# A change to a kernel

A Trainium2 kernel in raw Bass. Each change is traced through the code before it is run; then its result is given, and at the end why.

## The inputs

From the reference program:

~~~python
D_MODEL = 1024
BATCH = 1
SEQ = 512
DEPTH = 1
HEAD_DIM = 64
N_SB = 4
N_MOBA = 4
N_FOX = 4
N_DSA = 4
BRANCH_W = 4 * HEAD_DIM
N_BRANCH = 4
Q_BLOCK = 128
MOBA_BLOCK = 256
MOBA_TOPK = 3
MOBA_Q_CHUNK = 32
DSA_TOPK = 256
IDX_HEADS = 8
IDX_DIM = 32
T5_BUCKETS = 32
T5_MAX_DIST = 128
D_FF = 2816
CONV_W = 3
RMS_EPS = 1e-6
NEG_BIG = -1e30
IN_SIZES = (
    [BRANCH_W] * 3
    + [BRANCH_W] * 3
    + [BRANCH_W] * 3 + [N_FOX]
    + [BRANCH_W, HEAD_DIM, HEAD_DIM]
    + [IDX_HEADS * IDX_DIM, IDX_DIM, IDX_HEADS]
)
P_IN = int(sum(IN_SIZES))
IN_SPLITS = tuple(int(v) for v in np.cumsum(IN_SIZES)[:-1])
DEPTH_2 = 2
MIX_WIDTH = D_MODEL
N_GROUPS = 4
GROUP_WIDTH = MIX_WIDTH // N_GROUPS
EPS = 1e-6
ROPE_THETA = 10000.0
MLA_HEADS = 4
MLA_NOPE = 64
MLA_ROPE = 32
MLA_V = GROUP_WIDTH // MLA_HEADS
MLA_Q_LORA = 256
MLA_KV_LORA = 128
ATTN_BLOCK = 128
SG_HEADS = 4
SG_CHUNK = 128
SG_HALF = GROUP_WIDTH
HG_HEADS = 4
HG_KEY = 128
HG_VAL = GROUP_WIDTH // HG_HEADS
RET_QK = 64
def setup_inputs(seed=0):
    out = dict(first_inputs(seed))
    for name, value in second_inputs(seed + 1).items():
        if name != "x":
            out[name + "_2"] = value
    return out
def setup_inputs(seed=0):
    import zlib
    import numpy as np
    out = dict(_drawn_inputs(seed))
    spreads = {}
    factors = {}
    for name, (base, spread) in spreads.items():
        noise = np.random.default_rng([zlib.crc32(name.encode()), seed]).standard_normal(out[name].shape)
        drawn = base * np.exp(spread * noise) if base else spread * noise
        out[name] = __import__('jax').numpy.asarray(drawn.astype(out[name].dtype))
    for name, factor in factors.items():
        out[name] = (out[name] * factor).astype(out[name].dtype)
    return out
~~~

## The kernel

This version passes the check below. Parts that the changes do not touch are left out, as marked.

~~~python
import itertools
from contextlib import ExitStack
import numpy as np
import concourse.bass as bass
from concourse import mybir
F32 = mybir.dt.float32
F32R = mybir.dt.float32r
BF16 = mybir.dt.bfloat16
U8 = mybir.dt.uint8
I32 = mybir.dt.int32
ACT = mybir.ActivationFunctionType
ALU = mybir.AluOpType
# ... lines 13 to 21 left out
NH = 4
# ... lines 23 to 35 left out
UNIT_LEVELS = len(LEVELS) + 2
A_COLS = dict(sbq=0, sbk=256, sbv=512, mbq=768, mbk=1024, mbv=1280, fxq=1536, fxk=1792, fxv=2048,
              fxf=2304, dsq=2308, dsk=2564, dsv=2628, ixq=2692, ixk=2948, ixw=2980)
B_COLS = dict(cq=0, ckv=256, zu=416, zv=672, hq=928, hf=1440, hi=1952, hg=2208,
# ... lines 40 to 43 left out
STEPS = NH // 2 * UNIT_LEVELS
FILL = [4, 3, 4, 3, 4, 3, 4, 3, 4, 2, 2, 2, 1, 0]
LATENT = 100
TURNED_FIRST = (1, 9, 13)
BY_BANKS = ("uv", "sbq", "sbk", "sbv", "mbq", "mbk", "mbv", "fxv", "fxq", "fxk", "dsq", "ix", "gate",
            "hf", "hq", "cq", "hi", "rq", "rv", "rk", "zu", "zv", "rg", "hg")
# ... lines 50 to 158 left out
    def at(self, *what):
        known = self.book.known
        if known is None:
            return self.sem, 1
        name, n = known.marks[what]
        return self.book.sems[name], n
    def last(self):
        return self.sem, self.n
def program(nc, x, out, k, scratch, book):
# ... lines 168 to 204 left out
    def area(n, at=None):
# ... lines 206 to 244 left out
    def operand(at, n=DC):
# ... lines 246 to 278 left out
    hi = area(1024).rearrange("p (i d) -> p i d", i=TT)
# ... lines 280 to 298 left out
    gnt = chunks(area(1024))
    qtmp = area(512)
    assert spot[0] <= top, (spot[0], top)
    assert hT.shape == gnt.shape
# ... lines 303 to 322 left out
    SC, PT, OB = bank[4:6], bank[6], bank[7]
# ... lines 324 to 330 left out
    T = Engine(book, book.sems["tensor_done"], "tensor_done")
# ... lines 332 to 347 left out
    done_at = {}
# ... lines 349 to 352 left out
    def _(sp):
# ... lines 354 to 438 left out
        for l in range(LAYERS):
# ... lines 440 to 459 left out
            slab(w, B_COLS["hi"])
# ... lines 461 to 514 left out
    def _(pe):
# ... lines 516 to 635 left out
        def grains_fm(key, rhs, ring=2):
            s = slab_start(key, False, ring, True)
            last = len(rhs) - 1
            for b in range(2):
# ... lines 640 to 654 left out
                (done_at if b else done0_at)[key] = now[0]
                yield "end" if b else None
        def grains_tm(key, rhs, ring=2):
# ... lines 658 to 662 left out
            for tiles in ((0, 2), (1, 3)):
# ... lines 664 to 679 left out
                if tiles[0] == 1:
# ... lines 681 to 685 left out
                    done_at[key] = now[0]
# ... lines 687 to 707 left out
        def attention(tag, score, value, between, begun, behind):
# ... lines 709 to 716 left out
            for u in range(NH * TT):
# ... lines 718 to 722 left out
                for j in range(i + 1):
                    ins = pe.transpose(PT[:, j * P:j * P + P], p[:, j * P:j * P + P], ident)
# ... lines 725 to 732 left out
        def attentions(runs, between, start):
# ... lines 734 to 749 left out
            for v in range(len(runs) * n):
# ... lines 751 to 757 left out
                for j in range(i + 1):
                    ins = pe.transpose(PT[:, j * P:j * P + P], p[:, j * P:j * P + P], ident)
# ... lines 760 to 930 left out
        places = (SC[0], SC[1], PT, OB)
# ... lines 932 to 963 left out
        def ffn(tag, rhs, after, far, between=lambda q, kk: None):
            for n in range(FC):
                gemm_fm((tag, "up", n), rhs, after if n == 0 else None, wide=True)
                if n == 0:
                    squares(after, PT)
# ... lines 969 to 1019 left out
        for l in range(LAYERS):
            def rank_one(tag):
                pe.wait_ge(*T.at("rstd", tag, 0))
                for i in range(TT):
                    ins = pe.matmul(PT[:, i:i + 1], hrstd[:, i * P:i * P + P], ident[:, 0:1], start=True, stop=True)
# ... lines 1025 to 1027 left out
            squares(f"lm{l}", PT)
# ... lines 1029 to 1033 left out
            def key_rotation():
# ... lines 1035 to 1038 left out
                done_at["rot", 2, l] = now[0]
                yield "end"
            def query_rotation():
# ... lines 1042 to 1046 left out
                done_at["rot", 0, l] = now[0]
                yield "end"
            q_in = parts(op_hi, op_lo, 2)
            def latent_queries():
# ... lines 1051 to 1057 left out
                done_at["uq", 0, l] = now[0]
                yield "end"
            def rope_queries():
# ... lines 1061 to 1063 left out
                done_at["uq", 1, l] = now[0]
                yield "end"
            kv_in = parts(op_hi[:, 2:, :], op_lo[:, 2:, :], 1)
            def latent_keys():
# ... lines 1068 to 1072 left out
                done_at["uk", l] = now[0]
                yield "end"
            def latent_values():
# ... lines 1076 to 1078 left out
                done_at["uv", l] = now[0]
# ... lines 1080 to 1104 left out
            stream = itertools.chain(
                grains_tm(("hi", l), xk), key_rotation(), grains_fm(("hq", 1, l), xk),
                grains_fm(("rq", l), xk), grains_tm(("rv", l), xk), grains_fm(("rk", l), xk),
                latent_queries(), rope_queries(), latent_keys(), query_rotation(), latent_values(),
                grains_fm(("zu", l), xk, 1),
                grains_tm(("zv", l), xk, 1), grains_fm(("rg", l), xk, 1), grains_fm(("hg", l), xk, 1))
            stop, due = [], [0]
            def fill(n, ends=1):
                due[0] += n
                while due[0] > 0 and stop.count(now[0]) < ends:
                    due[0] -= 1
                    if next(stream, None) == "end":
                        stop.append(now[0])
            def level(n):
                c, lv = divmod(n, UNIT_LEVELS)
                if lv < DIAGONAL:
                    pe.wait_ge(*T.at("lvl_k", c, lv, l))
                for x in range(2):
                    hh = 2 * c + x
                    if n:
                        pe.wait_ge(*T.at("lvl_used", n - 1, x, l))
                    kk, qq = (hK[:, x, :], hQ[:, x, :]) if lv < DIAGONAL else (hk[:, hh, :], hq[:, hh, :])
                    for i in range(TT):
                        a, b = i * P, i * P + P
                        if lv == 0:
                            ins = pe.matmul(SC[x][0:64, a + 64:b], kk[:, a:a + 64], qq[:, a + 64:b], start=True, stop=True)
                        else:
                            for t in (a, a + 64):
                                ins = pe.matmul(SC[x][t - a:t - a + 64, t:t + 64], kk[:, t:t + 64], qq[:, t:t + 64],
                                                start=True, stop=True)
                    ins.then_inc(*T.up("lvl", n, x, l))
            def keys_turned(hh):
                pe.wait_ge(*T.at("kd", hh, l))
                if hh:
                    pe.wait_ge(*T.at("states", hh - 1, l))
                else:
                    pe.wait_ge(*T.at("rcol_in", l))
                for j in range(TT - 1):
                    ins = pe.transpose(PT[:, j * P:j * P + P], kd[:, j * P:j * P + P], ident)
                ins.then_inc(*T.up("kd_turned", hh, l))
            def key_values(hh):
                if hh == 0:
                    pe.wait_ge(*T.at("evac", "hi", l))
                pe.wait_ge(*T.at("kdT", hh, l))
                for j in range(TT - 1):
                    ins = pe.matmul(PT[:, j * HD:j * HD + HD], kdT[:, j * P:j * P + P], hi[:, j, hh * HD:hh * HD + HD],
                                    start=True, stop=True)
                ins.then_inc(*T.up("key_values", hh, l))
            def recurrence_out(c):
                if c == 0:
                    pe.wait_ge(*T.at("ms_read", f"kv{l}"))
                else:
                    pe.wait_ge(*T.at("gin", "h", 0, l))
                pe.wait_ge(*T.at("states", 2 * c + 1, l))
                for lv, x in itertools.product((2, UNIT_LEVELS - 1), range(2)):
                    pe.wait_ge(*T.at("lvl_used", c * UNIT_LEVELS + lv, x, l))
                for i in range(TT):
                    t = slice(i * P, i * P + P)
                    for x in range(2):
                        hh = 2 * c + x
                        ins = pe.matmul(OB[x * HD:x * HD + HD, t], hi[:, i, hh * HD:hh * HD + HD], scT[:, x, t], start=True,
                                        stop=(i == 0))
                    for x in range(2) if i else ():
                        ins = pe.matmul(OB[x * HD:x * HD + HD, t], hstate[:, x, i - 1, :], qd[:, x, t], start=False,
                                        stop=True)
                ins.then_inc(*T.up("hg_pv", c, l))
            def mean_square(tag, c, psum, src):
                pe.wait_ge(*T.at("gsq", tag, c, l))
                pe.matmul(psum[:, :], C("group"), src, start=True, stop=True).then_inc(*T.up("gms", tag, c, l))
# ... lines 1174 to 1184 stand in the diff
                    pe.wait_ge(*T.at("ms_read", f"q{l}"))
# ... lines 1186 to 1195 stand in the diff
                mean_square("h", 1, OB, gnt[:, 0, :])
                pe.wait_ge(*T.at("ms_read", "h", 0, l))
            def ret_swaps(n0):
                for n in (n0, n0 + 1):
                    src = (rk, rq)[n // 2][:, n % 2, :]
                    if n == 2:
                        pe.wait_ge(*T.at("ret_keys", l))
                    pe.matmul(bank[2 + n % 2][:, :], C("swap"), src, start=True, stop=True)\
                        .then_inc(*T.up("ret_swap", n, l))
            def score_mla(o, hh, i):
                if hh < 2 and i == 0:
                    pe.wait_ge(*T.at("lvl_used", STEPS - 1, hh, l))
                qk(o, qh[hh][0:MLA_D, :], kh[hh][0:MLA_D, :], i)
                return diagonal(o, i, "causal")
            def chunk(i):
                return slice(i * P, i * P + P)
            def ret_turn():
                for c in range(2):
                    pe.wait_ge(*T.at("ret_rot", c, l))
                    for j in range(TT - 1):
                        ins = pe.transpose(bank[2 + c][:, chunk(j)], rk[:, c, chunk(j)], ident)
                    ins.then_inc(*T.up("ret_turned", c, l))
            def ret_states():
                pe.wait_ge(*T.at("ret_rot", 2, l))
                for c, j, r in itertools.product(range(2), range(TT - 1), (0, HD)):
                        hh = 2 * c + r // HD
                        a = (hh // 2 * 3 + j) * HD
                        ins = pe.matmul(bank[2][r:r + HD, a:a + HD], gnr[hh // 2][:, j * P + r:j * P + r + HD],
                                        rv[:, j, hh * HD:hh * HD + HD], start=True, stop=True)
                ins.then_inc(*T.up("ret_states", l))
            def ret_score(hh):
                if hh == 0:
                    pe.wait_ge(*T.at("sgwT", l))
                if hh:
                    pe.wait_ge(*T.at("ret_w", hh - 1, l))
                for i in range(TT):
                    ins = pe.matmul(bank[3][:, chunk(i)], heads(rk, hh)[:, chunk(i)], heads(rq, hh)[:, chunk(i)],
                                    start=True, stop=True)
                ins.then_inc(*T.up("ret_score", hh, l))
            def ret_out(*heads_of):
                if heads_of[0] == 0:
                    pe.wait_ge(*T.at("rqd", l))
                if heads_of[0] == 2:
                    pe.wait_ge(*T.at("gout", "r", 0, l))
                pe.wait_ge(*T.at("ret_w", heads_of[-1], l))
                for i in range(TT):
                    for hh in heads_of:
                        r = hh % 2 * HD
                        ins = pe.matmul(bank[2][r:r + HD, chunk(i)], rv[:, i, hh * HD:hh * HD + HD],
                                        rw[:, hh % 2, chunk(i)], start=True, stop=(i == 0))
                    for hh in heads_of if i else ():
                        r = hh % 2 * HD
                        ins = pe.matmul(bank[2][r:r + HD, chunk(i)], ret_state[r:r + HD, hh // 2, i - 1, :],
                                        rqd[r:r + HD, hh // 2, chunk(i)], start=False, stop=True)
                ins.then_inc(*T.up("ret_pv", heads_of[-1], l))
            def centred(c):
                pe.wait_ge(*T.at("gin", "r", c, l))
                pe.matmul(bank[2][:, :], R("centre"), gnr[0], start=True, stop=True).then_inc(*T.up("centred", c, l))
            grains = {0: 2, 1: 2, 2: 2, 3: 2, 4: 2, 5: 1, 6: 2, 7: 2, 8: 1, 9: 2, 10: 1, 11: 1}
            new_tile = (2, 5, 8)
            lout_in = [lout_operand(i) for i in range(DC)]
            lout_first = fm_steps((f"lout{l}", 0), lout_in, f"lout{l}", LOUT_ORDER, True, 2)
            def between(u):
                now[0] = LATENT + u
                if u >= 14:
                    if u == 14:
                        turn[0] = 1
                    pe.wait_ge(*T.at("score_used", f"ml{l}", u))
# ... lines 1264 to 1270 left out
                if u == 13:
                    pe.wait_ge(*T.at("evac", "sgm", 1, l))
                    mean_square("r", 1, bank[3], gnr[1])
                if u not in new_tile and u in grains:
                    fill(1)
# ... lines 1276 to 1288 left out
                if u == 8:
                    pe.wait_ge(*T.at("ret_w", 3, l))
                    mean_square("r", 0, bank[3], gnr[1])
# ... lines 1292 to 1297 left out
            def behind_values(u):
                fill(grains.get(u, 0) - (u not in new_tile and u in grains))
# ... lines 1300 to 1306 left out
            assert done_at["hg", l] == LATENT + 11, done_at
# ... lines 1308 to 1318 left out
            def out_turn(c):
# ... lines 1320 to 1322 left out
                for i in range(TT):
                    ins = pe.transpose((PT, OB)[c % 2][:, i * P:i * P + P], scaled[:, c % 4, i * P:i * P + P], ident)
# ... lines 1325 to 1349 left out
            def gate_apart(key):
                pe.wait_ge(*T.at("ms_read", f"pl{l}", 0))
                pair_of[key] = 3
                for b, psum in enumerate((PT, OB)):
                    ins = products(psum[:, :], piece_cols(), yk)
                    piece_used(ins, *(("gemm", *key) if b else ("gemm0", *key)))
            for j in range(4):
# ... lines 1357 to 1362 left out
                if j == 0:
                    squares(f"pl{l}", PT)
# ... lines 1365 to 1394 left out
    def _(act):
# ... lines 1396 to 1412 left out
        def normed_input(tag, after, c, gain, dst, first_gain=None):
# ... lines 1414 to 1440 left out
        def attention(tag, between, begun, ahead):
# ... lines 1442 to 1450 left out
            for u in range(NH * TT):
# ... lines 1452 to 1457 left out
                act.activation(lprobT[:, u % 2, 0:n], PT[:, 0:n], ACT.Copy).then_inc(*A.up("probT", tag, u))
# ... lines 1459 to 1466 left out
        def attentions(tags, between):
# ... lines 1468 to 1476 left out
            for v in range(len(tags) * m):
# ... lines 1478 to 1482 left out
                act.activation(probT[:, u % 2, 0:n], PT[:, 0:n], ACT.Copy).then_inc(*A.up("probT", tag, u))
# ... lines 1484 to 1525 left out
        def stick_breaking():
# ... lines 1527 to 1539 left out
            for u in range(NH * TT):
# ... lines 1541 to 1548 left out
                act.activation(probT[:, u % 2, 0:n], PT[:, 0:n], ACT.Copy).then_inc(*A.up("probT", "sb", u))
# ... lines 1550 to 1592 left out
        for n in range(24):
# ... lines 1594 to 1598 left out
            act.activation(soft[:, n % 2, 0:w], (SC[0], SC[1], PT, OB)[m][:, 0:w], ACT.Relu)\
# ... lines 1600 to 1621 left out
        def ffn(tag, after, far, between=lambda n: None):
            root(PT[:, :], "ms", after, 0)
# ... lines 1624 to 1632 left out
        def conv_ffn():
            root(PT[:, :], "ms", "ffn", 0)
# ... lines 1635 to 1658 left out
        for l in range(LAYERS):
# ... lines 1660 to 1662 left out
            root(PT[:, :], "ms", f"lm{l}", 0)
# ... lines 1664 to 1677 left out
            def head_exps(hh):
# ... lines 1679 to 1687 left out
                if hh >= 2:
                    act.wait_ge(*A.at("states", hh - 2, l))
                act.activation(dend[:, hh % 2, :], ends, ACT.Exp).then_inc(*A.up("head_exp", hh, l))
            def rows_in(name, dst, f=ACT.Copy, tiles=range(TT)):
                s = evac_start((name, l))
                for i in tiles:
                    act.activation(dst[:, i, :], bank[2 * s + i // 2][:, i % 2 * 256:i % 2 * 256 + 256], f,
                                   scale=rcol[:, i:i + 1])\
                        .then_inc(*A.up(*(() if i % 2 == 0 else ("evac", name, l) if i == TT - 1 else ("evac0", name, l))))
# ... lines 1697 to 1709 left out
            def latent_in(n):
                if done_at["uq", 0, l] == n:
                    s = evac_start(("uq", 0, l))
                    act.wait_ge(*A.at("lvl", UNIT_LEVELS - 1, 1, l))
                    for hh in range(NH):
                        ins = act.activation(qh[hh][0:HD, :], bank[2 * s + hh // 2][hh % 2 * HD:hh % 2 * HD + HD, :],
                                             ACT.Copy, scale=MLA_D ** -0.5)
                        ins.then_inc(*A.up(*(("evac", "uq", 0, l) if hh == 3 else ())))
                if done_at["rot", 0, l] == n:
                    s = evac_start(("rot", 0, l))
                    for hh in range(NH):
                        ins = act.activation(qh[hh][HD:MLA_D, :], bank[2 * s][32 * hh:32 * hh + 32, :], ACT.Copy,
                                             scale=MLA_D ** -0.5)
                        ins.then_inc(*A.up(*(("evac", "rot", 0, l) if hh == 3 else ())))
                if done_at["uk", l] == n:
                    s = evac_start(("uk", l))
                    for hh in range(NH):
                        ins = act.activation(kh[hh][0:HD, :], bank[2 * s + hh // 2][hh % 2 * HD:hh % 2 * HD + HD, :],
                                             ACT.Copy)
                        ins.then_inc(*A.up(*(("evac", "uk", l) if hh == 3 else ())))
                if done_at["uv", l] == n:
                    copy_pair(("uv", l), [a.rearrange("p i d -> p (i d)") for a in mv])
            def group_square(tag, c, dst, src):
                act.activation(dst, src, ACT.Square).then_inc(*A.up("gsq", tag, c, l))
            sigmoids(0)
            ln_exp()
            keys(0)
            logs(0)
            act.wait_ge(*A.at("rcol", l))
            act.activation(rcol[:, :], PT[:, 0:TT], ACT.Copy).then_inc(*A.up("rcol_in", l))
            sigmoids(1)
            ln_exp()
            keys(1)
            head_exps(0)
            act.wait_ge(*A.at("rcol_in", l))
            def exps(n):
                c, lv = divmod(n, UNIT_LEVELS)
                if lv == QUAD:
                    act.wait_ge(*A.at("lvl_d", c, lv, l))
                    act.wait_ge(*A.at("lvl", n - 1, 1, l))
                    act.activation(hQ[:, :, :], hE[:, :, :], ACT.Exp).then_inc(*A.up())
                    act.activation(hK[:, :, :], hE[:, :, :], ACT.Exp, scale=-1.0).then_inc(*A.up("lvl_e", c, lv, l))
                if lv == 0:
                    act.wait_ge(*A.at("summed", 2 * c + 1, l))
                    if c:
                        act.wait_ge(*A.at("lvl_k", c - 1, QUAD - 1, l))
                        act.wait_ge(*A.at("lvl_e", c - 1, QUAD, l))
                    m = LEVELS[0]
                    ends = hS[:, 2 * c:2 * c + 2, :].rearrange("p x (n m) -> p x n m", n=TT)[:, :, :, m - 1]
                    act.activation(minus_ends.rearrange("p (x n) -> p x n", x=2), ends, ACT.Copy, scale=-1.0)\
                        .then_inc(*A.up("minus_ends", c, l))
                    for x, i in itertools.product(range(2), range(TT)):
                        t = slice(i * P, i * P + m)
                        act.activation(hE[:, x, t], hS[:, 2 * c + x, t], ACT.Exp, scale=-1.0,
                                       bias=hS[:, 2 * c + x, i * P + m - 1:i * P + m]).then_inc(*A.up())
                    act.wait_ge(*A.at("minus_ends", c, l))
                    for x, i in itertools.product(range(2), range(TT)):
                        t, n4 = slice(i * P + m, i * P + P), x * TT + i
                        act.activation(hE[:, x, t], hS[:, 2 * c + x, t], ACT.Exp, bias=minus_ends[:, n4:n4 + 1])\
                            .then_inc(*A.up(*(("lvl_e", c, lv, l) if n4 == 2 * TT - 1 else ())))
                elif lv < QUAD:
                    act.wait_ge(*A.at("lvl_d", c, lv, l))
                    e = hE.rearrange("p x (n two m) -> p (x n) two m", two=2, m=LEVELS[lv])
                    act.activation(e[:, :, 0, :], e[:, :, 0, :], ACT.Exp, scale=-1.0).then_inc(*A.up())
                    act.activation(e[:, :, 1, :], e[:, :, 1, :], ACT.Exp).then_inc(*A.up("lvl_e", c, lv, l))
            def keys_kept(hh):
                act.wait_ge(*A.at("kd_turned", hh, l))
                act.activation(kdT, PT[:, 0:3 * P], ACT.Copy).then_inc(*A.up("kdT", hh, l))
            exps(0)
            for n in range(STEPS):
# ... lines 1780 to 1785 stand in the diff
                    act.wait_ge(*A.at("evac", "rot", 2, l))
                    act.wait_ge(*A.at("lvl", UNIT_LEVELS - 1, 1, l))
# ... lines 1788 to 1795 stand in the diff
                    logs(1)
                if n == 1:
                    act.wait_ge(*A.at("evac", "ckv", l))
                    for i, t in enumerate((gnt[:, 1, :], qtmp)):
                        act.activation(t, cq[:, i, :], ACT.Square).then_inc(*A.up("sq", f"q{l}", i))
                    act.activation(gnt[:, 0, :], ckv, ACT.Square).then_inc(*A.up("sq", f"kv{l}", 0))
                if n == 2:
                    root(OB[:, :], "ms", f"q{l}")
                if n == 4:
                    root(OB[:, :], "ms", f"kv{l}", log=hn[:, 0, :], y=hn[:, 1, :])
                if n == 7:
                    first_parts(f"q{l}", two(cq), op_hi)
                if n == 8:
                    first_parts(f"kv{l}", [ckv], op_hi[:, 2:, :])
                if done_at["hi", l] == n - 1:
# ... lines 1811 to 1817 stand in the diff
                    act.wait_ge(*A.last())
                    group_square("h", 0, gnt[:, 0, :], hn[:, 0, :])
            latent_in(STEPS - 1)
            root(PT[:, :], "gms", "h", 0, l)
            def begun():
                act.wait_ge(*A.at("hg_pv", 1, l))
                act.activation(hn[:, 1, :], OB[:, :], ACT.Copy).then_inc(*A.up("gin", "h", 1, l))
                act.wait_ge(*A.last())
                group_square("h", 1, gnt[:, 0, :], hn[:, 1, :])
            def gelu_or_silu(name, dst, f):
                act.wait_ge(*A.at("evac", name, l))
                for c in range(2):
                    act.activation(dst[:, c, :], dst[:, c, :], f).then_inc(*A.up(*((name, l) if c else ())))
            def lout_first(i):
                if i == 3:
                    act.wait_ge(*A.at("score", f"ml{l}", NH * TT - 2))
                src = (cq, zu, hgate, rgate)[i // 2][:, i % 2, :]
                act.activation(lout_operand(i)[0], src, ACT.Copy).then_inc(*A.up("xh", f"lout{l}", i))
            def ahead(u):
                if done_at["zv", l] == LATENT + u - 1:
                    rows_in("zv", zv, tiles=range(2))
            def between(u):
                if u == 0:
                    root(OB[:, :], "gms", "h", 1, l, y=gnt[:, 1, :])
                if done_at["zv", l] == LATENT + u - 1:
                    rows_in("zv", zv, tiles=range(2, TT))
                    act.wait_ge(*A.last())
                    for i in (0, 2):
                        a = zv[:, i:i + 2, :]
                        act.activation(a, a, other_table(ACT.Gelu)).then_inc(*A.up(*(("zv", l) if i else ())))
                    gelu_or_silu("zu", zu, ACT.Gelu)
                    ln_exp()
                if u == 1:
                    for c in range(2):
                        act.wait_ge(*A.at("ret_turned", c, l))
                        for hh in (2 * c, 2 * c + 1):
                            r = hh % 2 * HD
                            views = [a[:, 0:3 * P].rearrange("p (j q) -> p j q", j=3)[:, :, r:r + HD]
                                     for a in (gnr[c], bank[2 + c])]
                            act.activation(views[0], views[1], ACT.Copy, scale=R("key", hh, 1))\
                                .then_inc(*A.up(*(("ret_keys", l) if hh == 3 else ())))
                if u in (6, 10):
                    act.wait_ge(*A.at("ret_pv", 1 if u == 6 else 3, l))
                    act.activation(gnr[0], bank[2][:, :], ACT.Copy).then_inc(*A.up("gin", "r", u // 10, l))
                if u in (7, 11):
                    act.wait_ge(*A.at("centred", u // 11, l))
                    group_square("r", u // 11, gnr[1], bank[2][:, :])
                if u in (12, 13):
                    i = u - 10
                    act.wait_ge(*A.at("sg_out", i - 2, l))
                    lout_first(i)
                if u in (8, 13):
                    root(bank[3][:, :], "gms", "r", u // 13, l)
                if u == 8:
                    act.wait_ge(*A.at("sgvar", l))
                    act.activation(sgst[:, :, 3], sgst[:, :, 1], ACT.Ln, bias=eps[:, 0:1]).then_inc(*A.up())
                    act.wait_ge(*A.last())
                    act.activation(sgst[:, :, 3], sgst[:, :, 3], ACT.Exp, scale=-0.5).then_inc(*A.up("sgroot", l))
                if done_at["rg", l] == LATENT + u - 1:
                    gelu_or_silu("rg", rgate, other_table(ACT.Silu))
                    ln_exp()
                if u == 15:
                    gelu_or_silu("hg", hgate, other_table(ACT.Silu))
                if u == 9:
                    act.wait_ge(*A.at("gout", "r", 0, l))
                    for i in (6, 0):
                        lout_first(i)
            attention(f"ml{l}", between, begun, ahead)
            act.wait_ge(*A.at("gout", "r", 1, l))
# ... lines 1887 to 1902 left out
            root(PT[:, :], "ms", f"pl{l}", 0)
            def out_row(c):
                act.wait_ge(*A.at("out_turned", c))
                act.activation(outrow[:, :, c * P:c * P + P],
                               (PT, OB)[c % 2][:, :].rearrange("p (i d) -> p i d", i=TT), ACT.Copy)\
# ... lines 1908 to 1975 left out
    def _(v):
# ... lines 1977 to 2275 left out
        def normed_rest(tag, c, gain, hi, lo):
            v.wait_ge(*V.at("xh", tag, c))
            last()
            stt(lo[:, c, :], h[:, c, :], gain[:, c:c + 1], hi[:, c, :].bitcast(F32), ALU.mult, ALU.subtract,
# ... lines 2280 to 2301 left out
        def proj(tag, then, gain, hi, lo):
            for j in range(4):
                for c in slab_added(tag, (), 1.0, j):
                    normed_rest(then, c, gain, hi, lo)
                    summed(then, c)
        def down(tag, scale, then, gain, hi, lo, stats=1, between=lambda q: None):
            for q in range(4):
# ... lines 2309 to 2311 left out
                for c in (2 * q, 2 * q + 1):
                    normed_rest(then, c, gain, hi, lo)
# ... lines 2314 to 2316 left out
        def hidden_rest(tag, n, far, a):
            hi, lo = hidden_at(n, far)
            v.wait_ge(*V.at("hh", tag, n))
            tt(lo, a, hi.bitcast(F32), ALU.subtract, "hidden", tag, n)
        r = nrm[:, 1, :]
        def gated(tag, after, far, between=lambda n: None):
            if after == "fin1":
                r1, v2 = total[:, 0, :], total[:, 1, :]
                rstd(PT[:, :], (after, 0), r1)
# ... lines 2326 to 2332 left out
            else:
                rstd(PT[:, :], (after, 0))
# ... lines 2335 to 2344 left out
        def conv_up():
            v.memset(padded[:, :, 0:2], 0.0).then_inc(*V.up())
            rstd(PT[:, :], ("ffn", 0))
# ... lines 2348 to 2410 left out
        for l in range(LAYERS):
# ... lines 2412 to 2418 left out
            rstd(PT[:, :], (f"lm{l}", 0), hrstd)
# ... lines 2420 to 2434 left out
            def sums(hh):
                v.wait_ge(*V.at("logf", hh, l))
                for i in range(TT):
                    f = hS[:, hh, i * P:i * P + P]
                    v.tensor_tensor_scan(f, f, f, 0.0, ALU.add, ALU.bypass)\
                        .then_inc(*V.up(*(("summed", hh, l) if i == TT - 1 else ())))
            def carried(hh):
                v.wait_ge(*V.at("head_exp", hh, l))
                if hh:
                    v.wait_ge(*V.at("kd_turned", hh - 1, l))
                if hh >= 2:
                    v.wait_ge(*V.at("hg_pv", 0, l))
                last()
                tt(qd[:, hh % 2, :], hq[:, hh, :], hT[:, 1, :], ALU.mult)
                tt(kd, hk[:, hh, :], hT[:, 0, :], ALU.mult, "kd", hh, l)
            def states(hh):
                v.wait_ge(*V.at("key_values", hh, l))
                made = PT[:, 0:3 * HD].rearrange("p (j d) -> p j d", j=3)
                v.tensor_copy(hstate[:, hh % 2, 0, :], made[:, 0, :]).then_inc(*V.up())
                for j in (1, 2):
                    last()
                    stt(hstate[:, hh % 2, j, :], hstate[:, hh % 2, j - 1, :], dend[:, hh % 2, j:j + 1], made[:, j, :],
                        ALU.mult, ALU.add, *(("states", hh, l) if j == 2 else ()))
# ... lines 2458 to 2472 left out
                c, lv = divmod(n, UNIT_LEVELS)
                v.wait_ge(*V.at("lvl_e", c, lv, l))
                if n:
                    v.wait_ge(*V.at("lvl", n - 1, 1, l))
                last()
                if lv == QUAD:
                    tt(hQ[:, :, :], hQ[:, :, :], hq[:, 2 * c:2 * c + 2, :], ALU.mult)
                    tt(hK[:, :, :], hK[:, :, :], hk[:, 2 * c:2 * c + 2, :], ALU.mult, "lvl_k", c, lv, l)
                    return
                m = LEVELS[lv]
                e = hE.rearrange("p x (n two m) -> p two (x n) m", two=2, m=m)
                tt(early_and_late(zu_at, 2 * S, m), late_and_early(hq_at + 2 * c * S, S * NH * 2, m)[:, ::-1], e, ALU.mult,
                   "lvl_k", c, lv, l)
            def masked(n):
                lv = n % UNIT_LEVELS
                m = levels[:, lv * P:lv * P + P][:, None, :].to_broadcast([P, TT, P])
                for x in range(2):
                    v.wait_ge(*V.at("lvl", n, x, l))
                    if lv == 3:
                        v.wait_ge(*V.at("lvl_used", n - 1, x, l))
                    last()
                    v.memset(stat[:, 0, 3:4], 0.0).then_inc(*V.up())
                    v.copy_predicated(scT[:, x, :].rearrange("p (i t) -> p i t", i=TT), m,
                                      SC[x][:, :].rearrange("p (i t) -> p i t", i=TT)).then_inc(*V.up("lvl_used", n, x, l))
            def key_rotated():
                s = evac_start(("rot", 2, l))
                t0 = qtmp[64:96, :]
                last()
                tt(t0, bank[2 * s][64:96, :], rope[64:96, 3, :], ALU.mult)
                tt(kpe, kpe, rope[64:96, 2, :], ALU.mult)
                last()
                tt(kpe, kpe, t0, ALU.subtract, "evac", "rot", 2, l)
            def query_turns():
                s = evac_start(("uq", 1, l))
                tt(rqd[:, 0, :], bank[2 * s][:, :], rope[:, 2, :], ALU.mult)
                tt(rqd[:, 1, :], bank[2 * s][:, :], rope[:, 3, :], ALU.mult, "evac", "uq", 1, l)
            def latent_root(n):
                y, t = nrm[:, 1, :], nrm[:, 2, :]
                last()
                if n == 4:
                    tt(t, t, y, ALU.mult)
                elif n == 5:
                    stt(t, t, -0.5, y, ALU.mult, ALU.mult)
                else:
                    stt(y, y, 1.5, t, ALU.mult, ALU.add, "rstd", f"q{l}")
            def recurrence_normed(c, y, t):
                rstd_last(("h", c, l), None, y, t)
                stt(hn[:, c, :], hn[:, c, :], g("hg")[:, c:c + 1], y, ALU.mult, ALU.mult, "hn", c, l)
            rows_out(("hf", 0, l), hS[:, 0:2, :])
            forget(0)
            forget(1)
            rows_out(("hq", 0, l), hq[:, 0:2, :])
            sums(0)
            sums(1)
            rows_out(("hf", 1, l), hS[:, 2:4, :])
            carried(0)
            for n in range(STEPS):
                lv = n % UNIT_LEVELS
                if lv < DIAGONAL:
                    scaled_pair(n)
                if n + 1 < STEPS and 0 < (n + 1) % UNIT_LEVELS < DIAGONAL:
                    distances(n + 1)
                if n and (n - 1) % UNIT_LEVELS >= 3:
                    masked(n - 1)
                if n == 0:
                    rows_out(("cq", l), cq)
                    forget(2)
                    forget(3)
# ... lines 2541 to 2552 stand in the diff
                    rstd_first(OB[:, :], (f"kv{l}",), hn[:, 1, :], gnt[:, 1, :])
                if n in (4, 5, 6):
                    latent_root(n)
                if n == 7:
                    last()
                    for i in range(2):
                        stt(cq[:, i, :], cq[:, i, :], g("q")[:, i:i + 1], nrm[:, 1, :], ALU.mult, ALU.mult,
                            "xn", f"q{l}", i)
                    rstd_last((f"kv{l}",), None, hn[:, 1, :], gnt[:, 1, :])
                if n == 8:
                    stt(ckv, ckv, g("kv")[:, 0:1], hn[:, 1, :], ALU.mult, ALU.mult, "xn", f"kv{l}", 0)
                    for i in range(2):
                        rest(f"q{l}", i, cq[:, i, :], op_hi[:, i, :], op_lo[:, i, :])
                if n == 9:
                    rest(f"kv{l}", 0, ckv, op_hi[:, 2, :], op_lo[:, 2, :])
                if done_at["hq", 1, l] == n - 1:
                    rows_out(("hq", 1, l), hq[:, 2:4, :])
                if done_at["rq", l] == n - 1:
                    rows_out(("rq", l), rq)
                if done_at["rk", l] == n - 1:
                    rows_out(("rk", l), rk, HD ** -0.5)
                if n - 1 == done_at["rot", 2, l]:
                    key_rotated()
# ... lines 2576 to 2581 stand in the diff
                    x0 = (rk, rq)[n // 2][:, n % 2, :]
                    t0 = rw[:, n % 2, :]
                    v.wait_ge(*V.at("ret_swap", n, l))
                    last()
                    tt(t0, bank[2 + n % 2][:, :], rope[:, 1, :], ALU.mult)
                    tt(x0, x0, rope[:, 0, :], ALU.mult)
                    last()
                    tt(x0, x0, t0, ALU.add, "ret_rot", n, l)
            def layer_norm(i):
                zi, st = zv[:, i, :], sgst[:, i, :]
                v.tensor_reduce(st[:, 0:1], zi, AX.X, ALU.add).then_inc(*V.up())
                last()
                ts(st[:, 0:1], st[:, 0:1], -1.0 / 256, None, ALU.mult, None)
                last()
                ts(zi, zi, st[:, 0:1], None, ALU.add, None)
                last()
                v.tensor_tensor_reduce(nrm[:, 2, 0:256], zi, zi, 1.0 / 256, 0.0, ALU.mult, ALU.add, st[:, 1:2])\
                    .then_inc(*V.up(*(("sgvar", l) if i == TT - 1 else ())))
                last()
            def gated_group(c):
                stt(gnr[1], bank[2][:, :], g("ret")[:, c:c + 1], nrm[:, 1, :], ALU.mult, ALU.mult)
                last()
                v.wait_ge(*V.at("rg", l))
                tt(rgate[:, c, :], rgate[:, c, :], gnr[1], ALU.mult, "gout", "r", c, l)
            def emptied(u):
                if u and done0_at["rg", l] == LATENT + u - 1:
                    half_out(("rg", l), rgate, 0)
                for name, dst in (("zu", zu), ("rg", rgate)):
                    if done_at[name, l] == LATENT + u - 1:
                        half_out((name, l), dst, 1)
            def between(u):
                if u == 12:
                    spatial_out(1)
                if u == 14:
                    lout_rest(3)
                    rstd(bank[3][:, :], ("r", 1, l))
                    gated_group(1)
                    v.wait_ge(*V.at("hg", l))
                    last()
                    tt(hgate[:, 0, :], hgate[:, 0, :], hn[:, 0, :], ALU.mult, "gout", "h", 0, l)
                    lout_rest(7)
                    last()
                    tt(hgate[:, 1, :], hgate[:, 1, :], hn[:, 1, :], ALU.mult, "gout", "h", 1, l)
                if u == 0:
                    rstd_first(OB[:, :], ("h", 1, l), gnt[:, 1, :], qtmp)
                if u == 0:
                    ret_rotated(0)
                    half_out(("zu", l), zu, 0)
                    ret_rotated(1)
                if u == 2:
                    ret_rotated(2, 3)
                if u == 1:
                    recurrence_normed(0, nrm[:, 1, :], nrm[:, 2, :])
                if u == 8:
                    rstd(bank[3][:, :], ("r", 0, l))
                    gated_group(0)
                if u == 9:
                    x, y, t = sgst[:, :, 1], sgst[:, :, 3], sgst[:, :, 4]
                    v.wait_ge(*V.at("sgroot", l))
                    stt(t, x, EPS, y, ALU.add, ALU.mult)
                    last()
                    tt(t, t, y, ALU.mult)
                    last()
                    stt(t, t, -0.5, y, ALU.mult, ALU.mult)
                    last()
                    stt(y, y, 1.5, t, ALU.mult, ALU.add)
                    last()
                    for i in range(TT):
# ... lines 2650 to 2689 left out
                if u == 5:
                    recurrence_normed(1, gnt[:, 1, :], qtmp)
# ... lines 2692 to 2726 left out
            rstd(PT[:, :], (f"pl{l}", 0))
# ... lines 2728 to 2777 left out
        v.tensor_copy(outrow[:, :, 6 * P:7 * P], PT[:, :].rearrange("p (i d) -> p i d", i=TT)).then_inc(*V.up("out_row", 6))
# ... lines 2779 to 2840 left out
~~~

## The check

Each version is built for the chip and then run in the instruction-level simulator with its race detector on. The run must end, and the outputs must be finite and agree with the reference within bounds. A version can fail by a data race, a semaphore race, a deadlock, NaN or inf, wrong values, a read of memory that it has not written, or a refusal by the build. The simulator fills memory that was never written with NaN and refuses most reads of bytes that still belong to an earlier tile. The race detector takes semaphore waits and drains, with what follows from them, as order. Queue order serves between TensorE's matmuls and transposes, except in the row-tile case below; on another engine it does not order a compute instruction's write after an earlier compute instruction's read, whatever the distance. It also counts as data races, when nothing orders them, two engines on one PSUM bank and 32-partition quadrant, reads included; two matmuls from different row tiles of one tiling mode into one bank and quadrant; and two Pool instructions in which different Q7 cores both read or both write the same 16 partitions, the cores being counted from each operand's start partition. A wait on an engine's compute instruction covers its earlier compute instructions. Most reads of SBUF or PSUM bytes last written under another tensor's name are refused, padding included.

## Change 1, to the kernel above

~~~diff
--- before.py
+++ after.py
@@ -1174,11 +1174,8 @@
             for n in range(STEPS):
                 now[0] = n
                 level(n)
-                fill(FILL[n], 1 if n < 9 else 2)
-                if n in (0, 4, 8, 10):
-                    keys_turned((0, 4, 8, 10).index(n))
-                if n in (3, 5, 9, 11):
-                    key_values((3, 5, 9, 11).index(n))
+                if n in (2, 5, 10, 13):
+                    key_values((2, 5, 10, 13).index(n))
                 if n == 2:
                     norm(f"q{l}", [gnt[:, 1, :], qtmp], 1)
                 if n == 4:
@@ -1186,10 +1183,12 @@
                     norm(f"kv{l}", [gnt[:, 0, :]], 2)
                 if n == UNIT_LEVELS:
                     recurrence_out(0)
-                if n == STEPS - 1:
-                    pe.wait_ge(*T.at("states", NH - 1, l))
-                    mean_square("h", 0, PT, gnt[:, 0, :])
+                fill(FILL[n], 1 if n < 9 else 2)
+                if n in (0, 3, 8, 11):
+                    keys_turned((0, 3, 8, 11).index(n))
             def recurrence_ends():
+                pe.wait_ge(*T.at("states", NH - 1, l))
+                mean_square("h", 0, PT, gnt[:, 0, :])
                 recurrence_out(1)
                 now[0] = LATENT - 1
                 fill(2)
@@ -1780,6 +1779,8 @@
                 c, lv = divmod(n, UNIT_LEVELS)
                 if lv in (1, 2, 3):
                     level_copy(n - 1)
+                if n > STEPS - 4:
+                    latent_in(n - 1)
                 if n + 1 < STEPS:
                     exps(n + 1)
                 if n == STEPS - 2:
@@ -1788,8 +1789,8 @@
                     for i in range(NH):
                         act.activation(kh[i][64:96, :], kpe, ACT.Copy)\
                             .then_inc(*A.up(*(("k_rot", l) if i == NH - 1 else ())))
-                if n in (1, 5, 9, 11):
-                    keys_kept((1, 5, 9, 11).index(n))
+                if n in (1, 4, 9, 12):
+                    keys_kept((1, 4, 9, 12).index(n))
                 if n in (1, 6, 9):
                     head_exps((1, 6, 9).index(n) + 1)
                 if n == 0:
@@ -1811,7 +1812,8 @@
                     rows_in("hi", hi)
                 if done_at["rv", l] == n - 1:
                     rows_in("rv", rv)
-                latent_in(n - 1)
+                if n <= STEPS - 4:
+                    latent_in(n - 1)
                 if n == UNIT_LEVELS + 1:
                     act.wait_ge(*A.at("hg_pv", 0, l))
                     act.activation(hn[:, 0, :], OB[:, :], ACT.Copy).then_inc(*A.up("gin", "h", 0, l))
@@ -2541,12 +2543,12 @@
                     s = evac_start(("ckv", l))
                     tt(ckv, bank[2 * s][:, :], hrstd, ALU.mult)
                     tt(kpe, bank[2 * s + 1][64:96, :], hrstd[64:96, :], ALU.mult, "evac", "ckv", l)
-                if n in (4, 6, 10, 12):
-                    states((4, 6, 10, 12).index(n))
-                if n in (2, 7, 10):
-                    carried((2, 7, 10).index(n) + 1)
-                if n in (2, 3):
-                    sums(n)
+                if n in (3, 6, 11):
+                    states((3, 6, 11).index(n))
+                if n in (3, 8, 10):
+                    carried((3, 8, 10).index(n) + 1)
+                if n in (1, 2):
+                    sums(n + 1)
                 if n == 3:
                     rstd_first(OB[:, :], (f"q{l}",))
                 if n == 5:
@@ -2576,6 +2578,7 @@
                 if n - 1 == done_at["uq", 1, l]:
                     query_turns()
             masked(STEPS - 1)
+            states(NH - 1)
             rstd_first(PT[:, :], ("h", 0, l))
             def ret_rotated(*which):
                 for n in which:
~~~

### Trace

1. The diff, hunk by hunk.
- PE loop: `key_values` moves from steps 3, 5, 9, 11 to 2, 5, 10, 13, and now precedes `norm`, `recurrence_out` and `fill`. It touches PT, kdT and hi.
- PE loop: `fill` follows them. `keys_turned` moves from 0, 4, 8, 10 to 0, 3, 8, 11. `mean_square("h", 0, PT, ...)` and its wait on `states` 3 move into `recurrence_ends`.
- ACT: for n = 11, 12, 13 `latent_in(n - 1)` runs before `exps(n + 1)`; for smaller n it stays late.
- ACT: `keys_kept` moves from 1, 5, 9, 11 to 1, 4, 9, 12 (PT to kdT).
- DVE: `states` moves from 4, 6, 10, 12 to 3, 6, 11 and after the loop. `carried` moves from 2, 7, 10 to 3, 8, 10. `sums(2)` and `sums(3)` move from n = 2, 3 to n = 1, 2.
- DVE: `states(NH - 1)` follows `masked(STEPS - 1)`.

2. Constants. FILL has 14 entries, one per step, and STEPS = 2 * UNIT_LEVELS, so UNIT_LEVELS = 7. No tensor or shape changes, so no space sum is needed and every operand remains legal for its engine.

3. Does the early `sums` have its input? `sums(2)` at DVE n = 1 waits for `logf` 2. ACT issues `logs(1)` at n = 0, and DVE ran `forget(2)` and `forget(3)` at n = 0. Nothing in `logs(1)` needs DVE n = 1 as far as the lines print. `sums(3)` at n = 2 is likewise fed. These close on the `logf` wait.

4. Head 1: is the PT chain closed? PE n = 2 makes `key_values` 0; DVE n = 3 runs `states(0)`, then `carried(1)`, whose `head_exp` 1 comes from ACT n = 1 and whose `kd_turned` 0 comes from PE n = 0. PE n = 3 `keys_turned(1)` waits for `kd` 1 and `states` 0. ACT n = 4 copies PT to kdT, PE n = 5 multiplies, DVE n = 6 runs `states(1)`. PT is overwritten only after `states` 0, and kdT is refilled after `kd_turned` 1, which follows key_values(0) on PE. A wait on a PE instruction covers the earlier ones, so this closes.

5. Does `recurrence_out(0)` at PE n = 7 have its inputs? It waits for `states` 1 (DVE 6), `ms_read` kv and `lvl_used` through step 6. DVE n = 7 performs `masked(6)` after `scaled_pair(7)`, which needs `lvl_e` for step 7 from ACT n = 6 and `lvl` 6 from PE. Neither needs PE to pass step 7. It closes.

6. Heads 2 and 3. `carried(2)` at DVE 8 waits `hg_pv` 0 (PE 7), then PE 8 turns, ACT 9 keeps, PE 10 multiplies, DVE 11 runs `states(2)`. `carried(3)` at DVE 10 waits `kd_turned` 2 before overwriting kd. PE 11 `keys_turned(3)` waits `states` 2; ACT 12, PE 13 and the last `states` follow. The moved `mean_square` waits `states` 3 before writing PT, and its `gsq` comes from ACT n = 8. No reversed pair is here.

7. ACT's earlier `latent_in` for n = 11 to 13. It consumes products filled at PE step n - 1, and its extra wait is `lvl` of step 6. PE reaches step n - 1 without `exps(n + 1)`. The order closes for the printed waits; the `evac_start` body is left out.

8. Now `key_values(0)` at PE n = 2. Its first wait is `pe.wait_ge(*T.at("evac", "hi", l))`. When does ACT evacuate hi? The line is `if done_at["hi", l] == n - 1: rows_in("hi", hi)`, so the grain count of hi decides.

9. Grain count. The yields inside `grains_fm` and `grains_tm` are left out, but the total is bounded. FILL sums to 39, `recurrence_ends` fills 2, and the `grains` dictionary sums to 20: 61 grains. The stream has nine slabs and six small generators with at least one yield each. `assert done_at["hg", l] == LATENT + 11` demands that the whole stream nearly use those 61. Nine slabs of 6 plus 6 is 60; slabs of 5 give 51 and slabs of 7 give 69. A slab has two equal halves, so 6 grains, three per half, fits, with one extra yield in a small generator. An uneven split between the two kinds of slab is not strictly excluded by the printed lines.

10. Running `fill` with 6 grains. At n = 0, 4 grains of hi are done. At n = 1, `due` is 3: two grains end hi, and `stop.count(1)` reaches 1. So `done_at["hi", l]` = 1. ACT therefore evacuates hi in its own step n = 2. Even 5 grains would give the same step; only 4 or fewer would give step 0.

11. What precedes that evacuation on ACT in step 2? In printed order: `level_copy(1)`, `exps(3)`, then `if n == 2: root(OB[:, :], "ms", f"q{l}")`, and only afterwards the `done_at["hi", l]` test. `root` reads the mean square of q from OB, which PE produces by `norm(f"q{l}", [gnt[:, 1, :], qtmp], 1)` in PE step 2.

12. Where is that `norm` on PE now? The new order in step 2 is `level(2)`, `key_values(0)`, then `norm`. PE therefore sits at the `evac` hi wait before issuing `norm`; ACT sits in `root` waiting for `norm` before issuing the evacuation. Could another engine supply either? `rows_in` is an ACT routine and mean squares come from PE matmuls, so none can. In the earlier code `key_values(0)` was in step 3, after `norm`, so ACT could pass `root` and reach `rows_in`. The Trainium skill (Debugging Trainium Hangs) names an unsatisfiable set of semaphore waits as a usual source of a hang; this is such a set.

13. Is anything met sooner? DVE steps 0 to 2 only read or scan data whose waits closed in step 3, and hS scans now start earlier, behind `logf`. No unordered access was found before the cycle, and the cycle depends on program order alone, not on timing.

14. Weighing. The PE/ACT cycle at step 2 holds on every schedule if hi ends in step 1, which the fill arithmetic and the `hg` assertion strongly indicate; the hidden yield placement is the only doubt. The other moves close on `states`, `kd`, `kdT` and `hg_pv`. The forecast is a deadlock.

Verdict before the run: it deadlocks (chance of passing: 21 in 100).

### Result

The version deadlocked.

~~~text
DeadlockException: Deadlock detected!
simulate(): machine quiescent with 21 timeline(s) still parked — deadlock:
  core 0 I-13448: parked on SemWait { wait: SyncWait { sync_type: semaphore, id: 102, ant_name: Some("scalar_done"), wait_mode: sem_ge_imm, wait_value: Some(571), wait_reg: None }, receive_overhead_ns: 12 }
  core 0 I-23687: parked on SemWait { wait: SyncWait { sync_type: semaphore, id: 100, ant_name: Some("tensor_done"), wait_mode: sem_ge_imm, wait_value: Some(204), wait_reg: None }, receive_overhead_ns: 8 }
  core 0 I-27193: parked on SemWait { wait: SyncWait { sync_type: semaphore, id: 100, ant_name: Some("tensor_done"), wait_mode: sem_ge_imm, wait_value: Some(203), wait_reg: None }, receive_overhead_ns: 7 }
[cut]
~~~

## Trying a fix

Step 12 found it. Reading the numbers through that order, `scalar_done` 571 is PE's wait for `evac` hi; `tensor_done` 203 is likely `key_values(0)`, awaited by DVE's `states(0)`, and 204 the `norm` that ACT's `root` awaits. The rest is cut. `norm` must precede `key_values(0)`.

~~~diff
--- before.py
+++ after.py
@@ -1175,8 +1175,8 @@
                 now[0] = n
                 level(n)
+                if n == 2:
+                    norm(f"q{l}", [gnt[:, 1, :], qtmp], 1)
                 if n in (2, 5, 10, 13):
                     key_values((2, 5, 10, 13).index(n))
-                if n == 2:
-                    norm(f"q{l}", [gnt[:, 1, :], qtmp], 1)
                 if n == 4:
                     pe.wait_ge(*T.at("ms_read", f"q{l}"))
~~~

PE now issues the q `norm` first, so ACT passes `root`, evacuates hi in the same step and releases `key_values(0)`, which releases `states(0)`. The other key steps keep their places. PT and OB remain separate, and no count or space changes. The remaining risk is a hidden ring or evacuation wait, or a race behind the old deadlock in the moved `latent_in` or `sums`; the traced chains all close, so passing is likely. Chance of passing: 83 in 100.

The patched version passed the check.

The pass confirms that putting the `norm` first cures the cycle (not run on a chip). It gives up only `key_values(0)` ahead of `norm` in step 2. "`norm` must precede `key_values(0)`" is too strong: `rows_in` could instead move before `root`. The bodies of `norm` and `root` are left out, so giving 203 and 204 to those instructions rests on a guess. No other hunk is proven alone.

## Why change 1 failed

The rule comes from the code's waits: a queue that waits in program order must not hold back an instruction that the engine supplying the wait needs first. Before the change `key_values(0)` stood in step 3, after the norm of step 2, so `root` could finish and `rows_in` follow. The Trainium skill (Debugging Trainium Hangs) lists unsatisfiable semaphore waits as a cause of kernel hangs, so a chip would hang too (not run).

The trace in hindsight. The forecast was right. Step 12 decided it, by setting the tensor order of step 2 against the scalar order from step 11. Recounted, FILL is 39, the `grains` dictionary 20, and with `fill(2)` the total is 61.

One step is false. Step 13 says "DVE steps 0 to 2 only read or scan data"; those steps also write, for example `rows_out(("cq", l), cq)` and the products that `scaled_pair` writes.

Steps 9 and 10 rested on the left-out yields; "three per half" was a guess. The two runs settle when hi ends. Had it ended in step 0, `rows_in` would have come in scalar step 1, before `root`, without this cycle. Had it ended in step 2 or later, the patched version would still have hung, since `key_values(0)` precedes that step's `fill`. So hi ends in step 1.

To carry over. When a wait moves earlier in one engine's program, list the instructions that now stand behind it, in the same step or a later one. Then check that the engine which satisfies the wait needs none of them first, directly or through another engine.
